# A change to a kernel

A Trainium2 kernel in Tile for eight cores. Each change is traced through the code before it is run; then its result is given, and at the end why.

## The inputs

From the reference program:

~~~python
D_MODEL = 1024
BATCH = 1
SEQ = 512
DEPTH = 2
CHUNK = 64
Q_BLOCK = 128
HEAD_DIM = 64
D_MIX = D_MODEL
A_HEADS = 6
A_LEFT_CHUNKS = 8
A_REL_MAX = 128
A_NUM_REL = CHUNK + A_REL_MAX
B_HEADS = 5
IDX_HEADS = 8
IDX_DIM = 32
TOPK_MAX = 256
C_HEADS = 5
C_Q_RANK = 384
C_KV_RANK = 256
C_NOPE = 64
C_ROPE = 32
C_V = 64
D_FF = 2816
ROPE_THETA = 10000.0
EPS = 1e-6
NEG = -1e30
A_W = A_HEADS * HEAD_DIM
B_W = B_HEADS * HEAD_DIM
C_W = C_HEADS * C_V
IN_SIZES = (A_W, A_W, A_W, B_W, B_W, B_W, IDX_HEADS * IDX_DIM, IDX_DIM, IDX_HEADS,
            C_Q_RANK, C_KV_RANK, C_ROPE)
D_IN = 3 * A_W + 3 * B_W + IDX_HEADS * IDX_DIM + IDX_DIM + IDX_HEADS + C_Q_RANK + C_KV_RANK + C_ROPE
kernel_name = "hybrid_streaming_chunkattn_dsa_mla_macaron"
_drawn_inputs = setup_float32
def setup_float32(seed: int = 0) -> dict:
    key = jax.random.key(0)
    ks = jax.random.split(key, 20)
    f32 = jnp.float32
    def nrm(k, shape, scale):
        return jax.random.normal(k, shape, f32) * scale
    def gain(k, n):
        return 1.0 + 0.02 * jax.random.normal(k, (DEPTH, n), f32)
    return {
        "x": jax.random.normal(ks[0], (BATCH, SEQ, D_MODEL), f32),
        "ffn1_norm": gain(ks[1], D_MODEL),
        "ffn1_w_gate": nrm(ks[2], (DEPTH, D_MODEL, D_FF), D_MODEL ** -0.5),
        "ffn1_w_up": nrm(ks[3], (DEPTH, D_MODEL, D_FF), D_MODEL ** -0.5),
        "ffn1_w_down": nrm(ks[4], (DEPTH, D_FF, D_MODEL), D_FF ** -0.5),
        "mix_norm": gain(ks[5], D_MODEL),
        "w_in": nrm(ks[6], (DEPTH, D_MODEL, D_IN), D_MODEL ** -0.5),
        "a_rel_bias": nrm(ks[7], (DEPTH, A_HEADS, A_NUM_REL), 0.1),
        "c_q_norm": gain(ks[8], C_Q_RANK),
        "c_kv_norm": gain(ks[9], C_KV_RANK),
        "c_w_uq": nrm(ks[10], (DEPTH, C_Q_RANK, C_HEADS * (C_NOPE + C_ROPE)), C_Q_RANK ** -0.5),
        "c_w_ukv": nrm(ks[11], (DEPTH, C_KV_RANK, C_HEADS * (C_NOPE + C_V)), C_KV_RANK ** -0.5),
        "w_out": nrm(ks[12], (DEPTH, D_MIX, D_MODEL), D_MIX ** -0.5),
        "ffn2_norm": gain(ks[13], D_MODEL),
        "ffn2_w_gate": nrm(ks[14], (DEPTH, D_MODEL, D_FF), D_MODEL ** -0.5),
        "ffn2_w_up": nrm(ks[15], (DEPTH, D_MODEL, D_FF), D_MODEL ** -0.5),
        "ffn2_w_down": nrm(ks[16], (DEPTH, D_FF, D_MODEL), D_FF ** -0.5),
        "final_norm": 1.0 + 0.02 * jax.random.normal(ks[17], (D_MODEL,), f32),
    }
def setup_float32(seed=0):
    import zlib
    import numpy as np
    out = dict(_drawn_inputs(seed))
    spreads = {}
    factors = {'ffn1_norm': 3.369,
     'mix_norm': 3.299,
     'a_rel_bias': 5.274,
     'c_q_norm': 8.0,
     'c_kv_norm': 8.0,
     'ffn2_norm': 4.291,
     'final_norm': 2.871}
    for name, (base, spread) in spreads.items():
        noise = np.random.default_rng([zlib.crc32(name.encode()), seed]).standard_normal(out[name].shape)
        drawn = base * np.exp(spread * noise) if base else spread * noise
        out[name] = __import__('jax').numpy.asarray(drawn.astype(out[name].dtype))
    for name, factor in factors.items():
        out[name] = (out[name] * factor).astype(out[name].dtype)
    return out
def setup_inputs():
    return {k: jnp.asarray(v).astype(jnp.bfloat16) for k, v in setup_float32(0).items()}
~~~

## The kernel

This version passes the check below. Parts that the changes do not touch are left out, as marked.

~~~python
import numpy as np
import ml_dtypes
import concourse.bass as bass
from concourse import mybir
F16 = mybir.dt.float16
F32 = mybir.dt.float32
BF = mybir.dt.bfloat16
ACT = mybir.ActivationFunctionType
ALU = mybir.AluOpType
AX = mybir.AxisListType
PSUM = bass.MemoryType.PSUM
G8 = [list(range(8))]
ALL = ("core_a", "core_b", "hbm")
EPS = 1e-6
NSTEP = 19
def input_shard_spec():
    return {
        "ffn1_w_gate": (None, None, ALL),
        "ffn1_w_up": (None, None, ALL),
        "ffn1_w_down": (None, ALL, None),
        "ffn2_w_gate": (None, None, ALL),
        "ffn2_w_up": (None, None, ALL),
        "ffn2_w_down": (None, ALL, None),
    }
# ... lines 25 to 28 left out
    def rope_tab(d):
        inv = np.float32(10000.0) ** (-np.arange(0, d, 2, dtype=np.float32) / np.float32(d))
        ang = (pos[:, None] * inv[None, :]).astype(np.float32)
        rows = np.arange(128) % d % (d // 2)
        return np.cos(ang)[:, rows].T, np.sin(ang)[:, rows].T
# ... lines 34 to 37 left out
    def rperm(d):
        m = np.zeros((128, 128), np.float32)
        h = d // 2
        for o in range(128):
            i = o % d
            if i < h:
                m[o + h, o] = -1.0
            else:
                m[o - h, o] = 1.0
        return m
# ... lines 48 to 71 left out
def kernel(tc, ins, outs):
    nc = tc.nc
    V, S, P, GP = nc.vector, nc.scalar, nc.tensor, nc.gpsimd
    tabs = {k: nc.inline_tensor(v, name="tab_" + k) for k, v in _tables().items()}
    from contextlib import ExitStack
    with ExitStack() as es:
        cpool = es.enter_context(tc.tile_pool(name="const", bufs=1))
        wpool = es.enter_context(tc.tile_pool(name="ffw", bufs=2))
        apool = es.enter_context(tc.tile_pool(name="atw", bufs=1))
        spool = es.enter_context(tc.tile_pool(name="sb", bufs=1))
        tpool = es.enter_context(tc.tile_pool(name="tmp", bufs=1))
        t2pool = es.enter_context(tc.tile_pool(name="tmp2", bufs=2))
        t3pool = es.enter_context(tc.tile_pool(name="tmp3", bufs=3))
        fpool = es.enter_context(tc.tile_pool(name="tmpf", bufs=5))
        ps = es.enter_context(tc.tile_pool(name="ps", bufs=6, space=PSUM))
        pm = es.enter_context(tc.tile_pool(name="pm", bufs=2, space=PSUM))
        def acc():
            return ps.tile([128, 512], F32, name="acc")
        def sm():
            return pm.tile([128, 512], F32, name="sm")
        es.enter_context(tc.manual_schedule(engines={mybir.EngineType.PE, mybir.EngineType.Activation, mybir.EngineType.DVE}))
        cb = cpool.tile([128, 768], BF, name="cb")
        S.dma_start(out=cb[:], in_=tabs["cb"][:, :])
        idb, jjb, twob, oneb = (cb[:, i * 128:(i + 1) * 128] for i in range(4))
        msel = cb[:, 512:768]
        X4 = spool.tile([128, 4, 1024], BF, name="b2")
# ... lines 98 to 100 left out
        gst = cpool.tile([66, 128], BF, name="gst")
# ... lines 102 to 113 left out
        cf = cpool.tile([128, 448], F32, name="cf")
        GP.dma_start(out=cf[:], in_=tabs["cf"][:, :])
        r64, r32, ii2, onef = cf[:, 0:128], cf[:, 128:256], cf[:, 256:320], cf[:, 320:448]
        idh = cpool.tile([128, 128], F16, name="idh")
        ffw, attw = {}, {}
        pend = []
        issued = []
        DEP = mybir.DependencyInfo(mybir.DependencyClass.Sync, mybir.DependencyReason.DATA)
        OUTST = 3
        def later(out, in_):
            pend.append((out, in_))
        def pump(n, after=None):
            for i in range(min(n, len(pend))):
                out, in_ = pend.pop(0)
                d = nc.sync.dma_start(out=out, in_=in_)
                if after is not None:
                    tc.add_manual_dep(d.ins, after.ins.name, DEP, reason="prefetch window")
                if len(issued) >= OUTST:
                    tc.add_manual_dep(d.ins, issued[-OUTST].ins.name, DEP, reason="few prefetches in flight")
                issued.append(d)
        def plan_ffn(l, which):
            g = wpool.tile([128, 8, 352], BF, name="wg")
            u = wpool.tile([128, 8, 352], BF, name="wu")
            d = wpool.tile([128, 3, 1024], BF, name="wd")
            wg_, wu_ = ins[which + "_w_gate"], ins[which + "_w_up"]
            for a, b_ in ((0, 4), (4, 8)):
                for t, w_ in ((g, wg_), (u, wu_)):
                    later(t[:, a:b_, :], w_[l, a * 128:b_ * 128].rearrange("(k p) f -> p k f", p=128))
            wdn = ins[which + "_w_down"][l]
            later(d[:, 0:2, :], wdn[0:256, :].rearrange("(k p) f -> p k f", p=128))
            later(d[0:96, 2, :], wdn[256:352, :])
            ffw[l, which] = (g, u, d)
        def plan_att(l):
            wt = apool.tile([128, 8, 3080], BF, name="win")
            for c0, c1 in ((1152, 3080), (0, 1152)):
                for k in range(8):
                    later(wt[:, k, c0:c1], ins["w_in"][l, k * 128:(k + 1) * 128, c0:c1])
            w = [wt[:, k, :] for k in range(8)]
            uq = apool.tile([128, 3, 480], BF, name="uq")
            ukv = apool.tile([128, 2, 640], BF, name="ukv")
            later(uq[:], ins["c_w_uq"][l].rearrange("(k p) f -> p k f", p=128))
            later(ukv[:], ins["c_w_ukv"][l].rearrange("(k p) f -> p k f", p=128))
            attw[l] = [w, wt, uq, ukv]
        def plan_wo(l):
            wo = apool.tile([128, 8, 1024], BF, name="wo")
            for t in range(0, 8, 2):
                later(wo[:, t:t + 2, :], ins["w_out"][l, t * 128:(t + 2) * 128].rearrange("(k p) f -> p k f", p=128))
            attw[l].append(wo)
        def repl_att(l):
            w, wt, uq, ukv = attw[l]
            wrep = apool.tile([128, 8, 2, 4, 32], BF, name="wrep")
            uqn = apool.tile([128, 3, 5, 64], BF, name="uqn")
            ukn = apool.tile([128, 2, 5, 64], BF, name="ukn")
            uqr = apool.tile([128, 3, 5, 4, 32], BF, name="uqr")
            for i, c in ((0, 2368), (1, 3048)):
                GP.tensor_copy(wrep[:, :, i, :, :], wt[:, :, c:c + 32].unsqueeze(2).to_broadcast([128, 8, 4, 32]))
            GP.tensor_copy(ukn[:], ukv[:].rearrange("p k (h c) -> p k h c", c=128)[:, :, :, 0:64])
            uqv = uq[:].rearrange("p k (h c) -> p k h c", c=96)
            GP.tensor_copy(uqn[:], uqv[:, :, :, 0:64])
            for k in range(3):
                GP.tensor_copy(uqr[:, k], uqv[:, k, :, 64:96].unsqueeze(2).to_broadcast([128, 5, 4, 32]))
            attw[l] = [w, wrep, uqn, uqr, ukn, ukv]
        plan_ffn(0, "ffn1")
        pump(2)
        xtok = spool.tile([64, 1024], BF, name="tok")
        nc.sync.dma_start(out=xtok[:], in_=ins["x"][0, bass.ds(pid * 64, 64), :])
        pump(4)
        nc.sync.dma_start(out=idh[:], in_=tabs["ch"][:, :])
        ropet = cpool.tile([128, 4, 64], F32, name="ropet")
        nc.sync.dma_start(out=ropet[:], in_=tabs["rope"][bass.ds(pid, 1)].rearrange("o p a b -> (o p) a b"))
        maskt = cpool.tile([128, 512], BF, name="maskt")
        nc.sync.dma_start(out=maskt[:], in_=tabs["mask"][bass.ds(pid, 1)].rearrange("o p a -> (o p) a"))
        toep = cpool.tile([96, 2, 576], BF, name="toep")
        nc.sync.dma_start(out=toep[:], in_=tabs["toep"][bass.ds(pid, 1)].rearrange("o p a b -> (o p) a b"))
        brow = cpool.tile([12, 192], BF, name="brow")
        nc.sync.dma_start(out=brow[:], in_=ins["a_rel_bias"][:, :, :].rearrange("l h r -> (l h) r"))
        p2 = cpool.tile([64, NSTEP + 1], F32, name="p2")
        nc.sync.dma_start(out=p2[:], in_=tabs["p2"][:, :])
        hot = cpool.tile([128, 1], F32, name="hot")
        V.memset(hot[:], 0.0)
        S.activation(hot[:], hot[:], ACT.Exp)
        gps = pm.tile([128, 66], BF, name="sm")
        P.transpose(gps[:], gst[:], idb[0:66, 0:66])
        gains = cpool.tile([128, 66], F32, name="gains")
        V.tensor_copy(gains[:], gps[:])
        def gain(nm, l):
            r0, n = goff[nm]
            return gains[:, r0 + l * n: r0 + (l + 1) * n]
        HI0 = spool.tile([128, 8, 512], BF, name="b0")
        LO0 = spool.tile([128, 8, 512], BF, name="b1")
        g0 = gain("ffn1_norm", 0)
        for k in range(8):
            tp = ps.tile([128, 512], BF, name="acc")
# ... lines 207 to 210 left out
        xT = spool.tile([128, 8, 64], F32, name="xT")
        def load_residual():
            xps = pm.tile([128, 8, 64], BF, name="sm")
            for k in range(8):
                P.transpose(xps[:, k, :], xtok[:, k * 128:(k + 1) * 128], idb[0:64, 0:64])
            V.tensor_copy(xT[:], xps[:])
            S.activation(sq[:], xT[:], ACT.Square)
        mhalf = cpool.tile([64, 2], F32, name="mhalf")
        GP.memset(mhalf[:], -0.5)
        mone = cpool.tile([128, 1], F32, name="mone")
        GP.memset(mone[:], -1.0)
        rv = cpool.tile([64, 1], F32, name="rv")
        GP.memset(rv[:], 1.0)
        GR = cpool.tile([128, 8, 64], F32, name="GR")
        sq = cpool.tile([128, 8, 64], F32, name="sq")
        QD = cpool.tile([128, 2, 8, 128], F16, name="QD")
        GP.memset(QD[:], 0.0)
        QI = cpool.tile([128, 2, 8, 64], F16, name="QI")
        GP.memset(QI[:], 0.0)
        XB = cpool.tile([128, 6, 64], F32, name="XB")
        GP.memset(XB[:], 0.0)
        bT = cpool.tile([96, 2, 12], BF, name="bT")
        edr = nc.dram_tensor("edr", [12, 576], BF)
        biases = {}
        def build_bias():
            bps = pm.tile([96, 2, 12], BF, name="sm")
            for i in range(2):
                P.transpose(bps[:, i, :], brow[:, i * 96:(i + 1) * 96], idb[0:12, 0:12])
            V.tensor_copy(bT[:], bps[:])
            ev = fpool.tile([12, 576], BF, name="f2k")
            for c0, c1 in ((0, 288), (288, 576)):
                p_ = sm()
                for i in range(2):
                    P.matmul(p_[0:12, 0:288], lhsT=bT[:, i, :], rhs=toep[:, i, c0:c1], start=(i == 0), stop=(i == 1))
                V.tensor_copy(ev[:, c0:c1], p_[0:12, 0:288])
            GP.dma_start(out=edr[:, :], in_=ev[:])
        def load_bias(l):
            bt = cpool.tile([128, 3, 512], BF, name="bias")
            base = edr[:, :]
            for t in range(3):
                for g in range(2):
                    hrow = l * 6 + 2 * t + g
                    src = bass.AP(base.tensor, hrow * 576, [[1, 64], [1, 512]])
                    S.dma_start(out=bt[g * 64:(g + 1) * 64, t, :], in_=src)
            GP.tensor_tensor(bt[:], bt[:], maskt[:].unsqueeze(1).to_broadcast([128, 3, 512]), op=ALU.add)
            biases[l] = bt
        PC = ((0, 5), (5, 8))
        def piece(flat, pc):
            a, b_ = pc
            return flat[:, a * 512:b_ * 512].rearrange("p (r k t) -> p r k t", r=8, t=64)
        def flat3(v4):
            return v4.rearrange("p r k t -> p r (k t)")
        def exchange(*jobs):
            with tc.collective(replica_groups=G8, shared_outs=[j[0] for j in jobs], sems=len(jobs)) as cc:
                for (o, i, kw), sem in zip(jobs, cc.sems):
                    inc = cc.remote_dma_broadcast_einops(o, i, remote_sem=sem, **kw)
                    cc.wait_inc(sem, inc, acquire=[o])
        def warm(n, after=None):
            p_ = sm()
            if after is not None:
                P.matmul(p_[0:1, 0:1], lhsT=after, rhs=after, start=True, stop=True)
            for _ in range(n):
                P.matmul(p_[:], lhsT=idb, rhs=cb[:, 0:512], start=True, stop=True)
        AG = dict(repeat="R p c -> S p R c")
        state = {}
        def start_norm(precise):
            state["hi"] = tpool.tile([128, 8, 64], F16, name="nhi8")
            state["lo"] = tpool.tile([128, 8, 64], F16, name="nlo8") if precise else None
        def norm_piece(pc):
            a, b_ = pc
            hi, lo = state["hi"], state["lo"]
            if lo is None:
                V.tensor_tensor(hi[:, a:b_, :], xT[:, a:b_, :], GR[:, a:b_, :], op=ALU.mult)
            else:
                xg = fpool.tile([128, b_ - a, 64], F32, name="f2k")
                V.tensor_tensor(xg[:], xT[:, a:b_, :], GR[:, a:b_, :], op=ALU.mult)
                S.copy(hi[:, a:b_, :], xg[:])
                V.tensor_tensor(lo[:, a:b_, :], xg[:], hi[:, a:b_, :], op=ALU.subtract)
            S.activation(sq[:, a:b_, :], xT[:, a:b_, :], ACT.Square)
        def rs_a():
            p_ = sm()
            for k in range(8):
                P.matmul(p_[0:64, 0:1], lhsT=sq[:, k, :], rhs=onef[:, 0:1], start=(k == 0), stop=(k == 7))
            vv = tpool.tile([64, 2], F32, name="nv")
            V.tensor_scalar(vv[:, 0:1], p_[0:64, 0:1], 1.0 / 1024, EPS, op0=ALU.mult, op1=ALU.add)
            V.tensor_scalar(vv[:, 1:2], vv[:, 0:1], rv[:], None, op0=ALU.mult)
            pw_ = tpool.tile([64, 2], F32, name="nrs")
            GP.tensor_tensor(pw_[:], vv[:], mhalf[:], op=ALU.pow)
            V.reciprocal(rv[:], vv[:, 0:1])
            return pw_
        def rs_b(pw_, nxt):
            dr = tpool.tile([64, 2, 64], F32, name="ndr")
            for i in range(2):
                V.tensor_scalar(dr[:, i, :], ii2[0:64, :], pw_[:, i:i + 1], None, op0=ALU.mult)
            p2_ = sm()
            P.matmul(p2_[:, 0:128], lhsT=onef[0:64, :], rhs=dr[:], start=True, stop=True)
            rc = tpool.tile([128, 2, 64], F32, name="rc")
            V.tensor_copy(rc[:], p2_[:, 0:128].rearrange("p (a b) -> p a b", b=64))
            GP.tensor_tensor(GR[:], gain(*nxt).unsqueeze(2).to_broadcast([128, 8, 64]),
                             rc[:, 0, :].unsqueeze(1).to_broadcast([128, 8, 64]), op=ALU.mult)
            return rc
        def ffn(l, which, precise, nxt, nxt_precise, npre=0, mid=None, late=None):
            wg, wu, wd = ffw[l, which]
            MS = (128, 128, 96)
            if precise:
                rhs = [[HI0[:, k, :] for k in range(8)], [LO0[:, k, :] for k in range(8)]]
            else:
                ht = spool.tile([128, 4096], F16, name="b0")
                hi = state["hi"]
                warm(6)
                exchange(*[(flat3(piece(ht, pc)), hi[:, pc[0]:pc[1], :].rearrange("p a b -> p (a b)"), AG) for pc in PC])
                rhs = [[piece(ht, pc)[:, :, k - pc[0], :] for pc in PC for k in range(*pc)]]
            np_ = len(rhs)
            G, U, acts = [], [], []
            CBs = []
            def silu(f):
                M = MS[f]
                CB = CBs[0]
                gs = fpool.tile([128, 512], F32, name="f2k")
                V.tensor_tensor(gs[0:M, :], G[f][0:M, :], CB[0:M], op=ALU.mult)
                th = fpool.tile([128, 512], F32, name="f2k")
                S.activation(th[0:M, :], gs[0:M, :], ACT.Tanh, scale=0.5)
                us = fpool.tile([128, 512], F32, name="f2k")
                V.tensor_tensor(us[0:M, :], U[f][0:M, :], CB[0:M], op=ALU.mult)
                V.scalar_tensor_tensor(gs[0:M, :], th[0:M, :], 1.0, gs[0:M, :], op0=ALU.add, op1=ALU.mult)
                hi = spool.tile([128, 512], F16, name=f"ah{f}")
                if precise:
                    V.tensor_tensor(us[0:M, :], gs[0:M, :], us[0:M, :], op=ALU.mult)
                    S.copy(hi[0:M, :], us[0:M, :])
                    lo = spool.tile([128, 512], F16, name=f"al{f}")
                    V.tensor_tensor(lo[0:M, :], us[0:M, :], hi[0:M, :], op=ALU.subtract)
                    acts.append((hi, lo))
                else:
                    V.tensor_tensor(hi[0:M, :], gs[0:M, :], us[0:M, :], op=ALU.mult)
                    acts.append((hi,))
            def gates(f, ks, i):
                for w, o in ((wg, G[f]), (wu, U[f])):
                    for k in ks:
                        mm = P.matmul(o[0:MS[f], :], lhsT=w[:, k, f * 128:f * 128 + MS[f]], rhs=rhs[i][k],
                                      start=(i == 0 and k == 0), stop=(i == np_ - 1 and k == 7))
                return mm
            if precise:
                load_residual()
            else:
                pw_ = rs_a()
                rc = rs_b(pw_, nxt)
            for f in range(3):
                G.append(acc())
                U.append(acc())
                if precise:
                    for k in range(8):
                        for i in range(2):
                            mm = gates(f, (k,), i)
                        if f == 0 and k == 4:
                            pw_ = rs_a()
                    if f == 0:
                        rc = rs_b(pw_, nxt)
                else:
                    mm = gates(f, range(*PC[0]), 0)
                    mm = gates(f, range(*PC[1]), 0)
                if f == 0:
                    CBt = spool.tile([128, 8, 64], F32, name="CB")
                    exchange((CBt[:], rc[:, 1, :], AG))
                    CBs.append(CBt[:].rearrange("p r t -> p (r t)"))
                    pump(npre, mm)
                if f == 1:
                    if mid is not None:
                        mid()
                    silu(0)
            silu(1)
            silu(2)
            pcs = ((0, 3), (3, 6), (6, 8)) if precise else PC
            yp = [spool.tile([128, 4096], F16, name=f"b{2 + i}") for i in range(np_)]
            yr = [spool.tile([128, 4096], F16, name=f"b{i}") for i in range(np_)]
            ys = {}
            def down(dt, fs):
                if dt not in ys:
                    ys[dt] = acc()
                y = ys[dt]
                for f in fs:
                    for j, a in enumerate(acts[f]):
                        P.matmul(y[:], lhsT=wd[0:MS[f], f, dt * 128:(dt + 1) * 128], rhs=a[0:MS[f], :],
                                 start=(f == 0 and j == 0), stop=(f == 2 and j == np_ - 1))
                if 2 not in fs:
                    return
                yv = y[:].rearrange("p (r t) -> p r t", r=8)
                pc = [c_ for c_ in pcs if c_[0] <= dt < c_[1]][0]
                dst = piece(yp[0], pc)[:, :, dt - pc[0], :]
                if dt % 2 == 0 or precise:
                    S.copy(dst, yv)
                else:
                    V.tensor_copy(dst, yv)
                if precise:
                    V.tensor_tensor(piece(yp[1], pc)[:, :, dt - pc[0], :], yv, dst, op=ALU.subtract)
            for dt in range(4):
                down(dt, (0, 1))
            for dt in range(4):
                down(dt, (2,))
            for dt in range(4, 8):
                down(dt, (0, 1, 2))
            if late is not None:
                late()
            exchange(*[(flat3(piece(yr[i], pc)), flat3(piece(yp[i], pc)), dict(rearrange="R p S c -> S p R c"))
                       for pc in pcs for i in range(np_)])
            start_norm(nxt_precise)
            warm(4)
            for pc in pcs:
                y = sm()
                n = 0
# ... lines 420 to 428 left out
        def attn(l, precise, nxt):
# ... lines 430 to 433 left out
            def proj(out, col):
                n = 0
                for p_ in hs:
                    for k in range(8):
                        P.matmul(out, lhsT=col(w[k]) if not isinstance(col, int) else wrep[:, k, col].rearrange("p a b -> p (a b)"), rhs=p_[:, k, :], start=(n == 0), stop=(n == 8 * nh - 1))
                        n += 1
            def cols(a, n=128):
                return lambda t: t[:, a:a + n]
            def b64(v, n):
                return v.unsqueeze(1).to_broadcast([v.shape[0], n, 64])
            def r64v(p_, n):
                return p_[:, 0:n * 64].rearrange("p (a b) -> p a b", b=64)
            def rot(x, nt, rm, ci, defer=False):
                p_ = sm()
                P.matmul(p_[:, 0:nt * 64], lhsT=rm, rhs=x, start=True, stop=True)
                t1 = fpool.tile([128, 8, 64], F32, name="f2k")
                GP.tensor_tensor(t1[:, 0:nt, :], x, b64(ropet[:, ci, :], nt), op=ALU.mult)
                def second():
                    t2 = fpool.tile([128, 8, 64], F32, name="f2k")
                    V.tensor_tensor(t2[:, 0:nt, :], r64v(p_, nt), b64(ropet[:, ci + 1, :], nt), op=ALU.mult)
                    return t1, t2
                return second if defer else second()
# ... lines 456 to 460 left out
            rc = rs_b(pw_, nxt)
# ... lines 462 to 473 left out
            xi = fpool.tile([128, 4, 64], F32, name="f2k")
            V.tensor_tensor(xi[:], r64v(pI, 4), b64(cb_, 4), op=ALU.mult)
            second = rot(xi[:], 4, r32, 2, True)
            kts = spool.tile([128, 8, 64], F16, name="ah0")
# ... lines 478 to 481 left out
            cb8 = tpool.tile([128, 64], F32, name="cb8")
            GP.tensor_scalar(cb8[:], cb_, 0.125, None, op0=ALU.mult)
            iw = tpool.tile([128, 4], F32, name="iw")
            V.tensor_copy(iw[0:64, :], pw[0:64, 0:8:2])
            V.tensor_copy(iw[64:128, :], pw[64:128, 1:8:2])
            ri = fpool.tile([128, 4, 64], F32, name="f2k")
            V.tensor_tensor(ri[:], t1[:, 0:4, :], t2[:, 0:4, :], op=ALU.add)
            NI = 2 if precise else 1
            rh = spool.tile([128, 2, 4, 64], F16, name="al0")
            ksrc = spool.tile([128, 3, 64], F16, name="ksrc")
            S.copy(rh[:, 0], ri[:])
            S.copy(ksrc[:, 0:3:2, :], ri[:, 2:4, :])
            if precise:
                V.tensor_tensor(rh[:, 1], ri[:], rh[:, 0], op=ALU.subtract)
                V.tensor_copy(ksrc[:, 1, :], rh[:, 1, 2, :])
                V.tensor_copy(ksrc[64:96, 2, :], rh[64:96, 1, 3, :])
            else:
                V.tensor_copy(ksrc[:, 1, :], rh[:, 0, 2, :])
            KX = spool.tile([128, 3072], F16, name="b2")
            KI = KX[:, 0:1536].rearrange("p (r a b) -> p r a b", r=8, a=3)
            KR = KI[:, :, 2, :]
            KL = KX[:, 1536:3072].rearrange("p (r b) -> p r b", r=8)
            exchange((KX[:, 0:1536].rearrange("p (r b) -> p r b", r=8), ksrc[:].rearrange("p a b -> p (a b)"), AG))
            for j in range(4):
                sl = slice(32 * j, 32 * j + 32)
                for q_ in range(NI):
                    (V if (q_ + j) % 2 else GP).tensor_copy(QI[sl, q_, j::4, :], rh[sl, q_, 0:2, :])
            Dw = spool.tile([128, NI, 4, 64], F16, name="al2")
            for p4 in range(4):
                V.tensor_scalar(Dw[:, 0, p4, :], ii2, iw[:, p4:p4 + 1], None, op0=ALU.mult)
                if precise:
                    V.scalar_tensor_tensor(Dw[:, 1, p4, :], ii2, iw[:, p4:p4 + 1], Dw[:, 0, p4, :], op0=ALU.mult, op1=ALU.subtract)
            for i in (0, 1, 2):
# ... lines 515 to 520 left out
            vs = spool.tile([64, 1024], F16, name="tok")
# ... lines 522 to 526 left out
            KT = spool.tile([128, 4096], F16, name="b1")
            KTa = KT[:, 0:1536].rearrange("p (r b) -> p r b", r=8)
            KTb = KT[:, 1536:4096].rearrange("p (r b) -> p r b", r=8)
            KTav = KTa.rearrange("p r (t k) -> p r t k", k=64)
            KTbv = KTb.rearrange("p r (t k) -> p r t k", k=64)
            VT = spool.tile([128, 4, 1024], F16, name="b0")
            TV = dict(repeat="R (a b) c -> S (R a) b c", sizes=dict(a=16, b=4))
            exchange((KTa, kts[:, 0:3, :].rearrange("p a b -> p (a b)"), AG), (VT[:, :, 0:704], vs[:, 0:704], TV))
# ... lines 535 to 537 left out
            def dots(p4):
                pd = acc()
                for n, (qa, ka) in enumerate(terms):
                    P.matmul(pd[:], lhsT=QI[:, qa, 2 * p4:2 * p4 + 2, :], rhs=KI[:, :, ka, :], start=(n == 0), stop=(n == len(terms) - 1))
                rlu = fpool.tile([128, 2, 512], F16, name="f2k")
                S.activation(rlu[:, 0], pd[:], ACT.Relu)
                if precise:
                    V.scalar_tensor_tensor(rlu[:, 1], pd[:], 0.0, rlu[:, 0], op0=ALU.max, op1=ALU.subtract)
                return rlu
            def wsum(p4, rlu):
                for n, (a, b_) in enumerate(terms):
                    P.matmul(pS[0:64, :], lhsT=Dw[:, a, p4, :], rhs=rlu[:, b_], start=(p4 == 0 and n == 0),
                             stop=(p4 == 3 and n == len(terms) - 1))
# ... lines 551 to 557 left out
            def bisect():
                sS = spool.tile([64, 512], F32, name="CB")
                rmx = tpool.tile([64, 1], F32, name="rmx")
                lo_ = tpool.tile([64, NSTEP + 1], F32, name="lo_")
                b_ = tpool.tile([64, NSTEP + 1], F32, name="b_")
                g_ = tpool.tile([64, NSTEP + 1], F32, name="g_")
# ... lines 564 to 566 left out
                rng = tpool.tile([64, 1], F32, name="rng")
                V.tensor_tensor(rng[:], rmx[:], lo_[:, 0:1], op=ALU.subtract)
                st = tpool.tile([64, NSTEP + 1], F32, name="steps")
                V.tensor_scalar(st[:], p2[:], rng[:], None, op0=ALU.mult)
                mB = spool.tile([64, 512], BF, name="al1")
                cnt = tpool.tile([64, NSTEP], F32, name="cnt")
                yield None
                def col(t, i):
                    return t[:, i:i + 1]
# ... lines 576 to 590 left out
            def bis(n):
                r = None
                for _ in range(n):
                    r = next(gen, None)
                return r
            bis(2)
            sc_, pt_ = {}, {}
            oT = spool.tile([128, 8, 64], F16, name="ah1")
            banks = {}
            def scores_mm(t, last=True):
                s_ = acc()
                mm = []
                if t < 3:
                    mm.append((jjb, bias[:, t, :]))
                kt = KTav[:, :, t, :] if t < 3 else KTbv[:, :, t - 3, :]
                mm.append((QD[:, 0, t, :], kt))
                if precise and t >= 5:
                    mm.append((QD[:, 1, t, :], kt))
                    mm.append((QD[:, 0, t, :], KLv[:, :, t - 5, :]))
                if t >= 5:
                    mm.append((qr[0:KRR, 2 * t - 10:2 * t - 8, :], KR[0:KRR, :, :]))
                    mm.append((msel[0:1, 0:128] if t == 5 else msel[0:1, 128:256], maskt[0:1, :]))
                for n, (a, b_) in enumerate(mm):
                    mi = P.matmul(s_[:], lhsT=a, rhs=b_, start=(n == 0), stop=(t not in (3, 4, 5) and n == len(mm) - 1))
                banks[t] = s_
                return mi
            def smax(t):
                s_ = banks[t]
                nmx = t3pool.tile([128, 1], F32, name="nmx")
                V.tensor_reduce(nmx[:], s_[:], axis=AX.X, op=ALU.max, negate=True)
                pr = t3pool.tile([128, 512], F16, name="pr")
                den = t3pool.tile([128, 1], F32, name="den")
                S.activation(pr[:], s_[:], ACT.Exp, bias=nmx[:], accum_out=den[:])
                return pr, den
            def diag(pr, den, fast=False):
                rd = t3pool.tile([128, 1], F32, name="rd")
                if fast:
                    V.reciprocal(rd[:], den[:])
                else:
                    GP.tensor_tensor(rd[:], den[:], mone[:], op=ALU.pow)
                dg = t3pool.tile([128, 128], F16, name="dg")
                (V if fast else GP).tensor_scalar(dg[:], idh[:], rd[:], None, op0=ALU.mult)
                return pr, dg
            def transp(pr, dg):
                pt = acc()
                for b_ in range(4):
                    P.matmul(pt[:, b_ * 128:(b_ + 1) * 128], lhsT=pr[:, b_::4], rhs=dg[:], start=True, stop=True)
                pts = t2pool.tile([128, 4, 128], F16, name="pts")
                S.copy(pts[:], pt[:].rearrange("p (a b) -> p a b", b=128))
                return pts
            def values(t, pts):
                po = sm()
                for g in range(2):
                    for b_ in range(4):
                        P.matmul(po[64 * g:64 * g + 64, 0:64], lhsT=VT[:, b_, (2 * t + g) * 64:(2 * t + g + 1) * 64],
                                 rhs=pts[:, b_, 64 * g:64 * g + 64], start=(b_ == 0), stop=(b_ == 3))
                S.copy(oT[:, t, :], po[:, 0:64])
            def cproj(out, nk, col, parts):
                n = 0
                for p_ in parts:
                    for k in range(nk):
                        P.matmul(out, lhsT=col(k), rhs=p_[:, k, :], start=(n == 0), stop=(n == len(parts) * nk - 1))
                        n += 1
            def hd(wt, h0, n_):
                return lambda k: wt[:, k, h0:h0 + n_, :].rearrange("p h c -> p (h c)")
# ... lines 656 to 660 left out
            xc = tpool.tile([128, 5, 64], F32, name="xc")
            V.tensor_tensor(xc[:], r64v(pC, 5), b64(cb_, 5), op=ALU.mult)
            sqc = fpool.tile([128, 5, 64], F32, name="f2k")
# ... lines 664 to 676 left out
            vc2 = tpool.tile([64, 2], F32, name="vc2")
            V.tensor_scalar(vc2[:, 0:1], pn[0:64, 0:1], 1.0 / 256, EPS, op0=ALU.mult, op1=ALU.add)
            V.tensor_scalar(vc2[:, 1:2], pn[0:64, 1:2], 1.0 / 384, EPS, op0=ALU.mult, op1=ALU.add)
            rs2 = tpool.tile([64, 2], F32, name="rs2")
            GP.tensor_tensor(rs2[:], vc2[:], mhalf[:], op=ALU.pow)
            xg = fpool.tile([128, 5, 64], F32, name="f2k")
            for nm, a, b_ in (("c_kv_norm", 0, 2), ("c_q_norm", 2, 5)):
# ... lines 684 to 691 left out
            dr2 = tpool.tile([64, 2, 64], F32, name="dr2")
# ... lines 693 to 705 left out
            ch = tpool.tile([128, 5, 64], F16, name="ch")
            cl = tpool.tile([128, 5, 64], F16, name="cl") if precise else None
# ... lines 708 to 747 left out
            xr = fpool.tile([128, 5, 64], F32, name="f2k")
# ... lines 749 to 755 left out
            if precise:
                klo = spool.tile([128, 3, 64], F16, name="klo")
                GP.memset(klo[0:64, 0, :], 0.0)
                V.tensor_tensor(klo[64:128, 0, :], pKv[64:128, 0, :], kts[64:128, 5, :], op=ALU.subtract)
                V.tensor_tensor(klo[:, 1:3, :], pKv[:, 1:3, :], kts[:, 6:8, :], op=ALU.subtract)
            jobs = [(KTb, kts[:, 3:8, :].rearrange("p a b -> p (a b)"), AG)]
            if precise:
                jobs.append((KL, klo[:].rearrange("p a b -> p (a b)"), AG))
                KLv = KL.rearrange("p r (t k) -> p r t k", k=64)
            jobs.append((VT[:, :, 704:1024], vc, TV))
            exchange(*jobs)
# ... lines 767 to 786 left out
            qr = spool.tile([128, 6, 64], F16, name="ah2")
            GP.memset(qr[:, 0, :], 0.0)
            KRR = 96 if precise else 32
            GP.tensor_tensor(qr[:, 1:6, :], t1[:, 0:5, :], t2[:, 0:5, :], op=ALU.add)
            if precise:
                rr = fpool.tile([128, 5, 64], F32, name="f2k")
# ... lines 793 to 798 left out
            plan_wo(l)
            plan_ffn(l, "ffn2")
            pump(10, mi)
            pC_ = transp(*dC)
# ... lines 803 to 817 left out
            values(7, pE_)
            def out_mm(tiles, pc):
                pO = acc()
                for dt in range(*pc):
                    for t in tiles:
                        P.matmul(pO[:, (dt - pc[0]) * 64:(dt - pc[0] + 1) * 64], lhsT=wo[:, t, dt * 128:(dt + 1) * 128], rhs=oT[:, t, :],
                                 start=(t == tiles[0]), stop=(t == tiles[-1]))
                return pO
# ... lines 826 to 828 left out
            ss, ds = {}, {}
            for t in (3, 4, 5):
                P.matmul(banks[t][:], lhsT=idb[0:64, :] if t == 5 else twob[0:64, :], rhs=mB[:], start=False, stop=True)
            pO1 = out_mm((0, 1, 2, 6, 7), (0, 8))
            ss[3] = smax(3)
# ... lines 834 to 846 left out
            for pc in PC:
                pO = out_mm((3, 4, 5), pc)
                xv = xT[:, pc[0]:pc[1], :]
                V.tensor_tensor(xv, xv, r64v(pO, pc[1] - pc[0]), op=ALU.add)
                norm_piece(pc)
        plan_att(0)
        ffn(0, "ffn1", True, ("mix_norm", 0), True, 18, build_bias, lambda: load_bias(0))
        repl_att(0)
        attn(0, True, ("ffn2_norm", 0))
        plan_ffn(1, "ffn1")
        plan_att(1)
        ffn(0, "ffn2", False, ("ffn1_norm", 1), False, 12)
        ffn(1, "ffn1", False, ("mix_norm", 1), False, 18, None, lambda: load_bias(1))
        repl_att(1)
        attn(1, False, ("ffn2_norm", 1))
        ffn(1, "ffn2", False, ("final_norm", 0), False)
        yt = pm.tile([64, 8, 128], F16, name="sm")
        for k in range(8):
            P.transpose(yt[:, k, :], state["hi"][:, k, :], idh[:])
        pw_ = rs_a()
        yo = spool.tile([64, 1024], BF, name="tok")
        S.activation(yo[:], yt[:].rearrange("p a b -> p (a b)"), ACT.Copy, scale=pw_[:, 1:2])
        YO = spool.tile([128, 4, 1024], BF, name="b3")
        exchange((YO[:], yo[:], dict(repeat="R (a b) c -> S (R a) b c", sizes=dict(a=16, b=4))))
        nc.sync.dma_start(out=outs[0][0].rearrange("(p b) c -> p b c", b=4), in_=YO[:])
~~~

## The check

Each version is built for the chip and then run in the instruction-level simulator with its race detector on. The run must end, and the outputs must be finite and agree with the reference within bounds. A version can fail by a data race, a semaphore race, a deadlock, NaN or inf, wrong values, a read of memory that it has not written, or a refusal by the build. The simulator fills memory that was never written with NaN and refuses most reads of bytes that still belong to an earlier tile. Tile gives a tile its slot at its first write; tiles of one tag take their slots in the order in which the code first writes them, while other ready work may be reordered; a deadlock over slots is found when the kernel is built.

## Change 1, to the kernel above

~~~diff
--- before.py
+++ after.py
@@ -89,7 +89,7 @@
             return ps.tile([128, 512], F32, name="acc")
         def sm():
             return pm.tile([128, 512], F32, name="sm")
-        es.enter_context(tc.manual_schedule(engines={mybir.EngineType.PE, mybir.EngineType.Activation, mybir.EngineType.DVE}))
+        es.enter_context(tc.manual_schedule(engines={mybir.EngineType.PE, mybir.EngineType.Activation, mybir.EngineType.DVE, mybir.EngineType.Pool}))
         cb = cpool.tile([128, 768], BF, name="cb")
         S.dma_start(out=cb[:], in_=tabs["cb"][:, :])
         idb, jjb, twob, oneb = (cb[:, i * 128:(i + 1) * 128] for i in range(4))
@@ -167,12 +167,17 @@
             uqr = apool.tile([128, 3, 5, 4, 32], BF, name="uqr")
             for i, c in ((0, 2368), (1, 3048)):
                 GP.tensor_copy(wrep[:, :, i, :, :], wt[:, :, c:c + 32].unsqueeze(2).to_broadcast([128, 8, 4, 32]))
+            attw[l] = [w, wrep, uqn, uqr, ukn, ukv]
+            state["uq"] = uq
+        def repl_c(l):
+            w, wrep, uqn, uqr, ukn, ukv = attw[l]
             GP.tensor_copy(ukn[:], ukv[:].rearrange("p k (h c) -> p k h c", c=128)[:, :, :, 0:64])
-            uqv = uq[:].rearrange("p k (h c) -> p k h c", c=96)
-            GP.tensor_copy(uqn[:], uqv[:, :, :, 0:64])
+            GP.tensor_copy(uqn[:], state["uq"][:].rearrange("p k (h c) -> p k h c", c=96)[:, :, :, 0:64])
+        def repl_q(l):
+            w, wrep, uqn, uqr, ukn, ukv = attw[l]
+            uqv = state["uq"][:].rearrange("p k (h c) -> p k h c", c=96)
             for k in range(3):
                 GP.tensor_copy(uqr[:, k], uqv[:, k, :, 64:96].unsqueeze(2).to_broadcast([128, 5, 4, 32]))
-            attw[l] = [w, wrep, uqn, uqr, ukn, ukv]
         plan_ffn(0, "ffn1")
         pump(2)
         xtok = spool.tile([64, 1024], BF, name="tok")
@@ -252,7 +257,6 @@
                     hrow = l * 6 + 2 * t + g
                     src = bass.AP(base.tensor, hrow * 576, [[1, 64], [1, 512]])
                     S.dma_start(out=bt[g * 64:(g + 1) * 64, t, :], in_=src)
-            GP.tensor_tensor(bt[:], bt[:], maskt[:].unsqueeze(1).to_broadcast([128, 3, 512]), op=ALU.add)
             biases[l] = bt
         PC = ((0, 5), (5, 8))
         def piece(flat, pc):
@@ -260,11 +264,22 @@
             return flat[:, a * 512:b_ * 512].rearrange("p (r k t) -> p r k t", r=8, t=64)
         def flat3(v4):
             return v4.rearrange("p r k t -> p r (k t)")
-        def exchange(*jobs):
-            with tc.collective(replica_groups=G8, shared_outs=[j[0] for j in jobs], sems=len(jobs)) as cc:
-                for (o, i, kw), sem in zip(jobs, cc.sems):
-                    inc = cc.remote_dma_broadcast_einops(o, i, remote_sem=sem, **kw)
-                    cc.wait_inc(sem, inc, acquire=[o])
+        class Exchange:
+            def __init__(self, *outs_):
+                self.outs = outs_
+                self.cm = tc.collective(replica_groups=G8, shared_outs=list(outs_), sems=len(outs_))
+                self.cc = self.cm.__enter__()
+            def send(self, *jobs):
+                for o, (i, kw), sem in zip(self.outs, jobs, self.cc.sems):
+                    inc = self.cc.remote_dma_broadcast_einops(o, i, remote_sem=sem, **kw)
+                    self.cc.wait_inc(sem, inc, acquire=[o])
+                self.cm.__exit__(None, None, None)
+        def open_ag():
+            state["ht"] = spool.tile([128, 4096], F16, name="b1")
+            state["ex"] = Exchange(*[flat3(piece(state["ht"], pc)) for pc in PC])
+        def open_x1():
+            state["KX"] = spool.tile([128, 3072], F16, name="b2")
+            state["ex"] = Exchange(state["KX"][:, 0:1536].rearrange("p (r b) -> p r b", r=8))
         def warm(n, after=None):
             p_ = sm()
             if after is not None:
@@ -298,7 +313,7 @@
             GP.tensor_tensor(pw_[:], vv[:], mhalf[:], op=ALU.pow)
             V.reciprocal(rv[:], vv[:, 0:1])
             return pw_
-        def rs_b(pw_, nxt):
+        def rs_b(pw_):
             dr = tpool.tile([64, 2, 64], F32, name="ndr")
             for i in range(2):
                 V.tensor_scalar(dr[:, i, :], ii2[0:64, :], pw_[:, i:i + 1], None, op0=ALU.mult)
@@ -306,19 +321,19 @@
             P.matmul(p2_[:, 0:128], lhsT=onef[0:64, :], rhs=dr[:], start=True, stop=True)
             rc = tpool.tile([128, 2, 64], F32, name="rc")
             V.tensor_copy(rc[:], p2_[:, 0:128].rearrange("p (a b) -> p a b", b=64))
+            return rc
+        def next_gain(rc, nxt):
             GP.tensor_tensor(GR[:], gain(*nxt).unsqueeze(2).to_broadcast([128, 8, 64]),
                              rc[:, 0, :].unsqueeze(1).to_broadcast([128, 8, 64]), op=ALU.mult)
-            return rc
-        def ffn(l, which, precise, nxt, nxt_precise, npre=0, mid=None, late=None):
+        def ffn(l, which, precise, nxt, nxt_precise, npre=0, mid=None, late=None, opener=None):
             wg, wu, wd = ffw[l, which]
             MS = (128, 128, 96)
             if precise:
                 rhs = [[HI0[:, k, :] for k in range(8)], [LO0[:, k, :] for k in range(8)]]
             else:
-                ht = spool.tile([128, 4096], F16, name="b0")
+                ht = state["ht"]
                 hi = state["hi"]
-                warm(6)
-                exchange(*[(flat3(piece(ht, pc)), hi[:, pc[0]:pc[1], :].rearrange("p a b -> p (a b)"), AG) for pc in PC])
+                state["ex"].send(*[(hi[:, pc[0]:pc[1], :].rearrange("p a b -> p (a b)"), AG) for pc in PC])
                 rhs = [[piece(ht, pc)[:, :, k - pc[0], :] for pc in PC for k in range(*pc)]]
             np_ = len(rhs)
             G, U, acts = [], [], []
@@ -343,6 +358,11 @@
                 else:
                     V.tensor_tensor(hi[0:M, :], gs[0:M, :], us[0:M, :], op=ALU.mult)
                     acts.append((hi,))
+            def factors(rc):
+                CBt = spool.tile([128, 8, 64], F32, name="CB")
+                Exchange(CBt[:]).send((rc[:, 1, :], AG))
+                CBs.append(CBt[:].rearrange("p r t -> p (r t)"))
+                next_gain(rc, nxt)
             def gates(f, ks, i):
                 for w, o in ((wg, G[f]), (wu, U[f])):
                     for k in ks:
@@ -352,8 +372,11 @@
             if precise:
                 load_residual()
             else:
+                warm(2)
                 pw_ = rs_a()
-                rc = rs_b(pw_, nxt)
+                warm(3)
+                rc = rs_b(pw_)
+                factors(rc)
             for f in range(3):
                 G.append(acc())
                 U.append(acc())
@@ -363,16 +386,18 @@
                             mm = gates(f, (k,), i)
                         if f == 0 and k == 4:
                             pw_ = rs_a()
+                        if f < 2 and k % 2 == 1:
+                            pump(2, mm)
                     if f == 0:
-                        rc = rs_b(pw_, nxt)
+                        rc = rs_b(pw_)
+                        factors(rc)
                 else:
                     mm = gates(f, range(*PC[0]), 0)
+                    if f < 2:
+                        pump((npre + 3) // 4, mm)
                     mm = gates(f, range(*PC[1]), 0)
-                if f == 0:
-                    CBt = spool.tile([128, 8, 64], F32, name="CB")
-                    exchange((CBt[:], rc[:, 1, :], AG))
-                    CBs.append(CBt[:].rearrange("p r t -> p (r t)"))
-                    pump(npre, mm)
+                    if f < 2:
+                        pump((npre + 3) // 4, mm)
                 if f == 1:
                     if mid is not None:
                         mid()
@@ -402,6 +427,7 @@
                     V.tensor_copy(dst, yv)
                 if precise:
                     V.tensor_tensor(piece(yp[1], pc)[:, :, dt - pc[0], :], yv, dst, op=ALU.subtract)
+            ex = Exchange(*[flat3(piece(yr[i], pc)) for pc in pcs for i in range(np_)])
             for dt in range(4):
                 down(dt, (0, 1))
             for dt in range(4):
@@ -410,8 +436,9 @@
                 down(dt, (0, 1, 2))
             if late is not None:
                 late()
-            exchange(*[(flat3(piece(yr[i], pc)), flat3(piece(yp[i], pc)), dict(rearrange="R p S c -> S p R c"))
-                       for pc in pcs for i in range(np_)])
+            ex.send(*[(flat3(piece(yp[i], pc)), dict(rearrange="R p S c -> S p R c")) for pc in pcs for i in range(np_)])
+            if opener is not None:
+                opener()
             start_norm(nxt_precise)
             warm(4)
             for pc in pcs:
@@ -458,7 +485,7 @@
             pI = acc()
             proj(pI[:, 0:64], cols(2112))
             proj(pI[:, 64:128], cols(2240))
-            rc = rs_b(pw_, nxt)
+            rc = rs_b(pw_)
             proj(pI[:, 128:192], 0)
             proj(pI[:, 192:256], 1)
             pw = acc()
@@ -497,15 +524,17 @@
                 V.tensor_copy(ksrc[64:96, 2, :], rh[64:96, 1, 3, :])
             else:
                 V.tensor_copy(ksrc[:, 1, :], rh[:, 0, 2, :])
-            KX = spool.tile([128, 3072], F16, name="b2")
+            KX = state["KX"]
             KI = KX[:, 0:1536].rearrange("p (r a b) -> p r a b", r=8, a=3)
             KR = KI[:, :, 2, :]
             KL = KX[:, 1536:3072].rearrange("p (r b) -> p r b", r=8)
-            exchange((KX[:, 0:1536].rearrange("p (r b) -> p r b", r=8), ksrc[:].rearrange("p a b -> p (a b)"), AG))
+            state["ex"].send((ksrc[:].rearrange("p a b -> p (a b)"), AG))
             for j in range(4):
                 sl = slice(32 * j, 32 * j + 32)
                 for q_ in range(NI):
                     (V if (q_ + j) % 2 else GP).tensor_copy(QI[sl, q_, j::4, :], rh[sl, q_, 0:2, :])
+            next_gain(rc, nxt)
+            repl_c(l)
             Dw = spool.tile([128, NI, 4, 64], F16, name="al2")
             for p4 in range(4):
                 V.tensor_scalar(Dw[:, 0, p4, :], ii2, iw[:, p4:p4 + 1], None, op0=ALU.mult)
@@ -531,7 +560,11 @@
             KTbv = KTb.rearrange("p r (t k) -> p r t k", k=64)
             VT = spool.tile([128, 4, 1024], F16, name="b0")
             TV = dict(repeat="R (a b) c -> S (R a) b c", sizes=dict(a=16, b=4))
-            exchange((KTa, kts[:, 0:3, :].rearrange("p a b -> p (a b)"), AG), (VT[:, :, 0:704], vs[:, 0:704], TV))
+            Exchange(KTa, VT[:, :, 0:704]).send((kts[:, 0:3, :].rearrange("p a b -> p (a b)"), AG), (vs[:, 0:704], TV))
+            repl_q(l)
+            for t in range(3):
+                V.tensor_tensor(bias[:, t, :], bias[:, t, :], maskt[:], op=ALU.add)
+            KLv = KL.rearrange("p r (t k) -> p r t k", k=64)
             pS = acc()
             pds = []
             terms = [(0, 0), (1, 0), (0, 1)] if precise else [(0, 0)]
@@ -677,6 +710,7 @@
             vc2 = tpool.tile([64, 2], F32, name="vc2")
             V.tensor_scalar(vc2[:, 0:1], pn[0:64, 0:1], 1.0 / 256, EPS, op0=ALU.mult, op1=ALU.add)
             V.tensor_scalar(vc2[:, 1:2], pn[0:64, 1:2], 1.0 / 384, EPS, op0=ALU.mult, op1=ALU.add)
+            x3 = Exchange(*([KTb] + ([KL] if precise else []) + [VT[:, :, 704:1024]]))
             rs2 = tpool.tile([64, 2], F32, name="rs2")
             GP.tensor_tensor(rs2[:], vc2[:], mhalf[:], op=ALU.pow)
             xg = fpool.tile([128, 5, 64], F32, name="f2k")
@@ -758,12 +792,8 @@
                 GP.memset(klo[0:64, 0, :], 0.0)
                 V.tensor_tensor(klo[64:128, 0, :], pKv[64:128, 0, :], kts[64:128, 5, :], op=ALU.subtract)
                 V.tensor_tensor(klo[:, 1:3, :], pKv[:, 1:3, :], kts[:, 6:8, :], op=ALU.subtract)
-            jobs = [(KTb, kts[:, 3:8, :].rearrange("p a b -> p (a b)"), AG)]
-            if precise:
-                jobs.append((KL, klo[:].rearrange("p a b -> p (a b)"), AG))
-                KLv = KL.rearrange("p r (t k) -> p r t k", k=64)
-            jobs.append((VT[:, :, 704:1024], vc, TV))
-            exchange(*jobs)
+            x3.send(*([(kts[:, 3:8, :].rearrange("p a b -> p (a b)"), AG)] + ([(klo[:].rearrange("p a b -> p (a b)"), AG)] if precise else [])
+                      + [(vc, TV)]))
             dB = diag(*sB)
             for g in range(2):
                 sl = slice(64 * g, 64 * g + 64)
@@ -798,7 +828,9 @@
             mi = scores_mm(6)
             plan_wo(l)
             plan_ffn(l, "ffn2")
-            pump(10, mi)
+            if l == 0:
+                plan_ffn(1, "ffn1")
+            pump(13, mi)
             pC_ = transp(*dC)
             scores_mm(7)
             bis(1)
@@ -826,6 +858,7 @@
             wo = attw[l][-1]
             bis(NSTEP)
             mB = got[0]
+            open_ag()
             ss, ds = {}, {}
             for t in (3, 4, 5):
                 P.matmul(banks[t][:], lhsT=idb[0:64, :] if t == 5 else twob[0:64, :], rhs=mB[:], start=False, stop=True)
@@ -849,23 +882,25 @@
                 xv = xT[:, pc[0]:pc[1], :]
                 V.tensor_tensor(xv, xv, r64v(pO, pc[1] - pc[0]), op=ALU.add)
                 norm_piece(pc)
+        def late(l):
+            load_bias(l)
+            repl_att(l)
+        def open_out():
+            state["YO"] = spool.tile([128, 4, 1024], BF, name="b3")
+            state["ex"] = Exchange(state["YO"][:])
         plan_att(0)
-        ffn(0, "ffn1", True, ("mix_norm", 0), True, 18, build_bias, lambda: load_bias(0))
-        repl_att(0)
+        ffn(0, "ffn1", True, ("mix_norm", 0), True, 18, build_bias, lambda: late(0), open_x1)
         attn(0, True, ("ffn2_norm", 0))
-        plan_ffn(1, "ffn1")
         plan_att(1)
-        ffn(0, "ffn2", False, ("ffn1_norm", 1), False, 12)
-        ffn(1, "ffn1", False, ("mix_norm", 1), False, 18, None, lambda: load_bias(1))
-        repl_att(1)
+        ffn(0, "ffn2", False, ("ffn1_norm", 1), False, 12, None, None, open_ag)
+        ffn(1, "ffn1", False, ("mix_norm", 1), False, 18, None, lambda: late(1), open_x1)
         attn(1, False, ("ffn2_norm", 1))
-        ffn(1, "ffn2", False, ("final_norm", 0), False)
+        ffn(1, "ffn2", False, ("final_norm", 0), False, 0, None, None, open_out)
         yt = pm.tile([64, 8, 128], F16, name="sm")
         for k in range(8):
             P.transpose(yt[:, k, :], state["hi"][:, k, :], idh[:])
         pw_ = rs_a()
         yo = spool.tile([64, 1024], BF, name="tok")
         S.activation(yo[:], yt[:].rearrange("p a b -> p (a b)"), ACT.Copy, scale=pw_[:, 1:2])
-        YO = spool.tile([128, 4, 1024], BF, name="b3")
-        exchange((YO[:], yo[:], dict(repeat="R (a b) c -> S (R a) b c", sizes=dict(a=16, b=4))))
-        nc.sync.dma_start(out=outs[0][0].rearrange("(p b) c -> p b c", b=4), in_=YO[:])
+        state["ex"].send((yo[:], dict(repeat="R (a b) c -> S (R a) b c", sizes=dict(a=16, b=4))))
+        nc.sync.dma_start(out=outs[0][0].rearrange("(p b) c -> p b c", b=4), in_=state["YO"][:])
~~~

### Trace

1. Hunks in order:
 - `manual_schedule` gains Pool.
 - `repl_att` keeps only the `wrep` copies. `repl_c` takes `ukn` and `uqn`, `repl_q` takes `uqr`; sources are tiles `ukv`, `uq` (apool, one slot each).
 - The mask add leaves `load_bias` (Pool) and becomes three V adds on `bias[:, t, :]` in `attn`.
 - `exchange` becomes class `Exchange`, with the collective entered early and `send` later. `open_ag` takes `ht` in tag `b1` (was `b0`); `open_x1` takes `KX` in `b2`; `open_out` takes `YO` in `b3`.
 - `rs_b` loses the `GR` write, which becomes `next_gain`.
 - `ffn`: `factors` writes `CB`; warm counts change; `pump(npre, mm)` is replaced by smaller pumps; `ex` opens before `down`.
 - `attn`: `repl_c`, `repl_q`, `KLv`, `x3`, `open_ag` are placed; `plan_ffn(1, "ffn1")` moves in; `pump(10, mi)` becomes `pump(13, mi)`.
 - Tail: `late`, openers, and the final send.

2. Pool order. The Pool queue now follows the written order. Can an early entry block something it needs? In `ffn`, `ex` opens after the gates of all three `f` have been written, so HI0/LO0 (`b0`, `b1`) have no reader later in the code. `open_x1` follows `ex.send`, whose source `yp[0]` held `b2`; the send comes before the new tile. No later Pool instruction is needed by those earlier readers on the printed lines.

3. Pairing of collectives. `state["ex"]` is set by `open_x1` and consumed in `attn` at `state["ex"].send((ksrc...`. It is set by `open_ag` after `bis(NSTEP)` and consumed at the head of the next `ffn`. `factors` uses its own local object after that send. `x3` opens after the KTa/VT send and is closed before `open_ag`. The zip order KTb, KL, VT equals the order of the jobs. With `precise` false both lists drop KL. Each sem meets its own job.

4. Moved tags. `ht` is now `b1`. In `attn` `b1` holds KT, whose last printed readers are the score matmuls into `banks[t]`; the tail matmuls after `open_ag` read `mB`, not KT. In the non-precise `ffn`, `yr` is `b0` and `yp` is `b2`, so neither collides with `ht`. KLv is only a view; it is read only under `precise and t >= 5`. This place is sound on the printed lines, though the calls for some `t` are left out.

5. `GR`. `norm_piece` reads GR. In `ffn`, `factors` calls `next_gain(rc, nxt)`; in `attn`, `next_gain` stands after the QI copies. Both precede the final `norm_piece` calls, and `rc` comes from the same `rs_b`. Closed.

6. Mask add. The V adds are in bf16 on SBUF, same operands as before. They come before `scores_mm` is even defined, so readers follow them. The assignment of `bias` inside `attn` is on a left-out line; nothing is inferred from it.

7. Prefetch count. Which loads have been issued when `repl_c` reads `ukv` and `uq`? First the list before the first `ffn`: `plan_ffn(0, "ffn1")` adds 2 × 2 = 4 for g/u and 2 for d, total 6. `pump(2)` and `pump(4)` issue all 6, so `pend` is empty.
 `plan_att(0)` then adds 2 column ranges × 8 k = 16 `win` pieces, then `later(uq[:], ...)` as number 17 and `later(ukv[:], ...)` as number 18.

8. The old code ran `pump(npre, mm)` with npre = 18 at `f == 0`, so all 18 went out. The new precise branch has `if f < 2 and k % 2 == 1: pump(2, mm)`.
 - f = 0: k = 1 issues entries 1 and 2; k = 3 issues 3 and 4; k = 5 issues 5 and 6; k = 7 issues 7 and 8.
 - f = 1: k = 1 issues 9 and 10; k = 3, 11 and 12; k = 5, 13 and 14; k = 7, 15 and 16.
 - f = 2: the condition is false.
 Total 2 × 4 × 2 = 16. `npre` is not used by the precise branch any more: the old call is deleted, and the two `(npre + 3) // 4` pumps stand in the `else`. Does 18 against 16 matter? Entries 17 and 18, `uq` and `ukv`, remain in `pend`.

9. Is there another pump before the read? `late(0)` runs `load_bias` and `repl_att`, which read only `wt`; its 16 pieces were issued, so `wrep` is good. The printed code up to `repl_c(l)` in `attn(0)` has no pump. The next printed one is `pump(13, mi)`, after `mi = scores_mm(6)`, well below `repl_c` and `repl_q`. Left-out lines in `ffn` and `attn` are unchanged; in the passing version `pend` was empty there, so they had no need to pump.

10. Consequence. `GP.tensor_copy(ukn[:], ukv[:]...)` and `GP.tensor_copy(uqn[:], state["uq"][:]...)` appear in program order before any write to `ukv` or `uq`. `repl_q` reads `uq` as well. Tile tracks dependencies in the order of the code, so the later DMA becomes a write after those reads, not their producer. At layer 0 these are the first tiles of tags `uq` and `ukv`, so no earlier load supplied the bytes, and a tile gets its slot only at a first write that has not come. Could loose scheduling bring the DMA forward? No: the read is recorded first, and the DMA also carries a manual dependency on `mi`. The read meets unwritten memory on every schedule.

11. Remaining prefetch counts. In the non-precise `ffn`, npre = 12 gives 15 // 4 = 3 per call, four calls, 12. At `attn(0)` the list is 2 + 4 + 6 + 6 = 18; 13 go out (uq, ukv, wo, all of ffn2, one of ffn1), leaving 5. `plan_att(1)` makes 23; 12 go out, leaving 11. `ffn(1, "ffn1")` has 21 // 4 = 5 per call, up to 20, so the list drains before `late(1)`. The ffn1 weights lead that list and are issued in `ffn(0, "ffn2")`. Layer 1 is therefore fed; only layer 0 starves.

12. `plan_ffn(1, "ffn1")` inside `attn(0)`: wpool has two slots per tag. The tiles run ffn1(0), ffn2(0), ffn1(1); the third reuses the first's slot, whose readers are finished in code order by then. No cycle follows from it.

13. Weighing. Steps 2 to 6 and 12 leave nothing certain. Steps 7 to 10 give a certain fault: two loads short, and the two missing ones are exactly the tiles that `repl_c` and `repl_q` copy. The expected first failure is a read of `ukv`/`uq` never written. A build-time stall over a slot not yet given is the less likely form, and NaN downstream would be its later effect.

Verdict before the run: it reads memory that it has not written, or goes out of bounds (chance of passing: 4 in 100).

### Result

The version read memory that it had not written, or went out of bounds.

~~~text
concourse.bass_interp.WorkerFailure: Worker process crashed during simulation: 1 (exit code 1), 5 (exit code 1), 6 (exit code 1), 7 (exit code 1), 8 (exit code 1)
Worker 1 raised RuntimeError: Attempt to read data for sbuf tensor ukv_248 (id: 36) accessed memory that's uninitialized
(The other workers' errors are in this exception's `raised`, and on stderr.)
~~~

## Trying a fix

Steps 7 to 10 found it: Worker 1's `ukv_248` (id 36) is layer 0's `ukv`, entry 18 against 16 pumped, read by `repl_c`; `uq` is entry 17. Pumping on odd `k` for every `f` supplies both in `f == 2` and keeps the pace of two.

~~~diff
--- before.py
+++ after.py
@@ -387,5 +387,5 @@
                         if f == 0 and k == 4:
                             pw_ = rs_a()
-                        if f < 2 and k % 2 == 1:
+                        if k % 2 == 1:
                             pump(2, mm)
                     if f == 0:
~~~

At f = 2, k = 1, entries 17 and 18 go out; later pumps find an empty list. At `attn(0)` 16 entries remain to plan from and 13 leave, so 3 stay. With `plan_att(1)` that makes 21; 12 leave, then 9 drain before `late(1)`. No tile or slot is added. The remaining risk is a second fault behind the first, in the early collective entries or the strict Pool order, partly on left-out lines. Chance of passing: 85 in 100.

The patched version passed the check.

The run confirms that the two missing loads were the only fault the check could find; the patched version was not run on a chip. The patch cures the fault: the loads are emitted before their readers, with no wait added elsewhere. The pumps of this `ffn` are no longer confined to `f < 2`: the last two of the 18 loads leave in `f == 2` and wait for a matmul there. A `pump(2)` before `repl_c(l)` would also supply them, untried.

## Why change 1 failed

The deciding rule comes from the code: a load in `pend` is no instruction until `pump` emits it, so a read emitted earlier has no producer to wait for. Before the change `pump(npre, mm)`, with npre = 18, emptied the list in the first `ffn`. A chip would be harmed: `ukn`, `uqn` and `uqr` would copy whatever bytes lay there, before the weights' loads were even issued (not run).

The trace in hindsight. Steps 7 to 10 decided it. One clause of step 9 is wrong: `load_bias` reads `edr`, not `wt`; as neither it nor `repl_att` reads `uq` or `ukv`, the conclusion stands. Step 9 relied on unchanged left-out lines having no pump; the message bears that out. The passing run of the patched version, which changes only the condition of one pump, also leaves steps 2 to 6 and 12 without a contradiction in the simulator. The counts of step 11 from `attn(0)` on belong to the failing version; in the patched version 3, then 9 entries are left over, and layer 1 is still fed. The alternatives in step 13, a build stall or NaN, did not occur.

To carry over. When one prefetch call is split into several smaller ones, multiply the calls by their counts, compare the total with the queued entries, and check that the last entries go out before their first reader in the code.
